# A change to a kernel

A Trainium2 kernel in Tile. Each change is traced through the code before it is run; then its result is given, and at the end why.

## The inputs

From the reference program:

~~~python
D_MODEL = 1024
BATCH = 1
SEQ = 1024
DEPTH = 2
MEM_LEN = 256
BRANCH_WIDTH = D_MODEL // 2
N_BRANCH = 3
DA_QK_DIM = 64
DA_V_DIM = 2 * DA_QK_DIM
DA_WIDTH = BRANCH_WIDTH
DA_HEADS = DA_WIDTH // DA_V_DIM
DA_QK_WIDTH = 2 * DA_HEADS * DA_QK_DIM
RW_HEAD = 64
RW_WIDTH = BRANCH_WIDTH
RW_HEADS = RW_WIDTH // RW_HEAD
RW_DECAY_LORA = 64
RW_AAA_LORA = 64
RW_SHIFT_WIDTH = 3 * RW_WIDTH + RW_DECAY_LORA + RW_AAA_LORA
MU_SPLITS = (RW_WIDTH, 2 * RW_WIDTH, 3 * RW_WIDTH, 3 * RW_WIDTH + RW_DECAY_LORA)
CA_HEADS = 4
CA_WIDTH = BRANCH_WIDTH
CA_HEAD_DIM = CA_WIDTH // CA_HEADS
ROPE_THETA = 500000.0
ROPE_FRAC = 4
Q_BLOCK = 128
NORM_EPS = 1e-6
GN_EPS = 64e-5
IN_SIZES = (
    DA_QK_WIDTH, DA_QK_WIDTH, DA_WIDTH, DA_WIDTH,
    RW_WIDTH, RW_WIDTH, RW_WIDTH, RW_DECAY_LORA, RW_AAA_LORA,
    RW_WIDTH,
    CA_WIDTH, CA_WIDTH,
    N_BRANCH * D_MODEL,
)
IN_WIDTH = sum(IN_SIZES)
IN_SPLITS = tuple(sum(IN_SIZES[:i + 1]) for i in range(len(IN_SIZES) - 1))
def setup_inputs(seed: int = 0) -> dict:
    key = jax.random.key(seed)
    ks = jax.random.split(key, 24)
    L = DEPTH
    n = lambda k, shape, s: s * jax.random.normal(k, shape, jnp.float32)
    return {
        'x': n(ks[0], (BATCH, SEQ, D_MODEL), 1.0),
        'mem': n(ks[1], (BATCH, MEM_LEN, D_MODEL), 1.0),
        'norm_g': 1.0 + n(ks[2], (L, D_MODEL), 0.05),
        'mem_norm_g': 1.0 + n(ks[3], (L, D_MODEL), 0.05),
        'w_in': n(ks[4], (L, D_MODEL, IN_WIDTH), D_MODEL ** -0.5),
        'w_mem_kv': n(ks[5], (L, D_MODEL, 2 * CA_WIDTH), D_MODEL ** -0.5),
        'da_q_norm': 1.0 + n(ks[6], (L, DA_QK_DIM), 0.05),
        'da_k_norm': 1.0 + n(ks[7], (L, DA_QK_DIM), 0.05),
        'da_lambda': n(ks[8], (L, 4, DA_QK_DIM), 0.1),
        'da_subln': 1.0 + n(ks[9], (L, DA_V_DIM), 0.05),
        'rw_mu': jax.random.uniform(ks[10], (L, RW_SHIFT_WIDTH), jnp.float32),
        'rw_w0': -3.0 + n(ks[11], (L, RW_WIDTH), 1.0),
        'rw_w_up': n(ks[12], (L, RW_DECAY_LORA, RW_WIDTH), 0.1),
        'rw_a0': n(ks[13], (L, RW_WIDTH), 0.1),
        'rw_a_up': n(ks[14], (L, RW_AAA_LORA, RW_WIDTH), RW_AAA_LORA ** -0.5),
        'rw_k_k': 0.85 + n(ks[15], (L, RW_WIDTH), 0.05),
        'rw_k_a': 1.0 + n(ks[16], (L, RW_WIDTH), 0.05),
        'rw_r_k': n(ks[17], (L, RW_HEADS, RW_HEAD), 0.1),
        'rw_ln_g': 1.0 + n(ks[18], (L, RW_WIDTH), 0.05),
        'rw_ln_b': n(ks[19], (L, RW_WIDTH), 0.02),
        'ca_q_norm': 1.0 + n(ks[20], (L, CA_HEAD_DIM), 0.05),
        'ca_k_norm': 1.0 + n(ks[21], (L, CA_HEAD_DIM), 0.05),
        'w_branch': n(ks[22], (L, N_BRANCH, BRANCH_WIDTH, D_MODEL), BRANCH_WIDTH ** -0.5),
        'w_out': n(ks[23], (L, D_MODEL, D_MODEL), D_MODEL ** -0.5),
    }
def setup_inputs(seed=0):
    import zlib
    import numpy as np
    out = dict(_drawn_inputs(seed))
    spreads = {}
    factors = {'mem_norm_g': 8.0,
     'da_q_norm': 3.146,
     'da_k_norm': 3.028,
     'da_lambda': 3.619,
     'da_subln': 3.262,
     'rw_a0': 3.156,
     'rw_k_k': 3.698,
     'rw_ln_b': 6.058,
     'ca_q_norm': 8.0,
     'ca_k_norm': 8.0}
    for name, (base, spread) in spreads.items():
        noise = np.random.default_rng([zlib.crc32(name.encode()), seed]).standard_normal(out[name].shape)
        drawn = base * np.exp(spread * noise) if base else spread * noise
        out[name] = __import__('jax').numpy.asarray(drawn.astype(out[name].dtype))
    for name, factor in factors.items():
        out[name] = (out[name] * factor).astype(out[name].dtype)
    return out
~~~

## The kernel

This version passes the check below. Parts that the changes do not touch are left out, as marked.

~~~python
import math
from contextlib import ExitStack
from itertools import islice
import numpy as np
import concourse.bass as bass
import concourse.tile as tile
from concourse import mybir
from concourse._compat import with_exitstack
F32 = mybir.dt.float32
F32R = mybir.dt.float32r
BF16 = mybir.dt.bfloat16
I32 = mybir.dt.int32
# ... lines 13 to 15 left out
P = 128
S = 1024
D = 1024
DEPTH = 2
NK = D // P
M = 256
NT = S // P
C = 64
EPS = 1e-6
# ... lines 25 to 28 left out
T_RWR, T_RWK, T_RWV, T_LORA, T_RWZ = 16, 20, 24, 28, 29
T_CAQ, T_CAZ, T_GATE = 33, 37, 41
N_IN = 65
_sizes = dict(g=8, mg=8, mu=13, w0=4, a0=4, kk=4, ka=4, rk=4, lg=4, lb=4,
              caq=1, cak=1, daq=1, dak=1, sub=1)
PC, _o = {}, 0
for _k, _n in _sizes.items():
    PC[_k] = (_o, _o + _n)
    _o += _n
NPAR = _o
# ... lines 39 to 49 left out
TA, TB = 2, 2
# ... lines 51 to 71 left out
def layout(inp):
    L = DEPTH
    f = {k: np.asarray(v) for k, v in inp.items()}
    def tiles(w):
# ... lines 76 to 82 left out
    par = np.concatenate([
# ... lines 84 to 95 left out
        "w_in": tiles(f["w_in"]),
        "w_mem": tiles(f["w_mem_kv"]),
# ... lines 98 to 103 left out
def trunk(ctx, tc, io, out, layers=DEPTH, dump=None):
    nc = tc.nc
    PSUM, DRAM = bass.MemoryType.PSUM, bass.MemoryType.DRAM
    cp = ctx.enter_context(tc.tile_pool(name="cp", bufs=1))
    lp = ctx.enter_context(tc.tile_pool(name="lp", bufs=1))
    hp = ctx.enter_context(tc.tile_pool(name="hp", bufs=1))
    wp = ctx.enter_context(tc.tile_pool(name="wp", bufs=2))
    tp = ctx.enter_context(tc.tile_pool(name="tp", bufs=2))
    dp = ctx.enter_context(tc.tile_pool(name="dp", bufs=1, space=DRAM))
    pj = ctx.enter_context(tc.tile_pool(name="pj", bufs=2, space=PSUM))
    pa = ctx.enter_context(tc.tile_pool(name="pa", bufs=2, space=PSUM))
    pu = ctx.enter_context(tc.tile_pool(name="pu", bufs=1, space=PSUM))
    pg = ctx.enter_context(tc.tile_pool(name="pg", bufs=3, space=PSUM))
    con = cp.tile([P, NCON], F32, name="con")
    par = cp.tile([P, DEPTH, NPAR], F32, name="par")
# ... lines 119 to 121 left out
    ones = cp.tile([P, 1], F32, name="ones")
# ... lines 123 to 135 left out
    def ttv(o, a, b, op, eng=None):
        (eng or nc.vector).tensor_tensor(o, a, b, op=op)
    def stt(o, a, s, b, op0, op1):
        nc.vector.scalar_tensor_tensor(o, a, s, b, op0=op0, op1=op1)
    def split(hi, lo, src, eng=None):
        nc.scalar.activation(hi, src, AF.Copy)
        ttv(lo, src, hi.bitcast(F32), ALU.subtract, eng)
    def rsqrt(o, ms, n, scale, eps, post=1.0, tag="rs"):
        v = tp.tile([P, 16], F32, name="rs_v", tag=tag + "_v")[:, :n]
        t = tp.tile([P, 16], F32, name="rs_t", tag=tag + "_t")[:, :n]
        i = tp.tile([P, 16], I32, name="rs_i", tag=tag + "_i")[:, :n]
        nc.vector.tensor_scalar(v, ms, scale, eps, op0=ALU.mult, op1=ALU.add)
        nc.vector.tensor_scalar(i, v.bitcast(I32), 1, None, op0=ALU.arith_shift_right)
        nc.vector.tensor_scalar(i, i, -1, 0x5F3759DF, op0=ALU.mult, op1=ALU.add)
        y = i.bitcast(F32)
        for k in range(3):
            ttv(t, y, y, ALU.mult)
            stt(t, t, -0.5, v, ALU.mult, ALU.mult)
            if k < 2:
                stt(y, t, 1.5, y, ALU.add, ALU.mult)
            else:
                stt(o, t, 1.5, y, ALU.add, ALU.mult)
        if post != 1.0:
            nc.vector.tensor_scalar(o, o, post, None, op0=ALU.mult)
    def weight(src, eng=None, wp=wp):
        raw = wp.tile([P, 8 * P], F32, name="w_raw", tag="w_raw", bufs=2)
        hi = wp.tile([P, 8 * P], F32R, name="w_hi", tag="w_hi", bufs=2)
        lo = wp.tile([P, 8 * P], F32R, name="w_lo", tag="w_lo", bufs=2)
        nc.sync.dma_start(raw, src.rearrange("p k c -> p (k c)"))
        split(hi, lo, raw, eng or nc.gpsimd)
        return (hi.rearrange("p (k c) -> p k c", k=src.shape[1]),
                lo.rearrange("p (k c) -> p k c", k=src.shape[1]))
    def product(ps, w, act, nk, cols, toks):
        n = 0
        for k in range(nk):
            for a, b in ((0, 0), (0, 1), (1, 0)):
                nc.tensor.matmul(ps, w[a][:, k, cols], act[b][:, k, toks],
                                 start=n == 0, stop=n == 3 * nk - 1)
                n += 1
    def half(h):
        return slice(h * 512, h * 512 + 512)
    def project(h, l, j, take, eng=None):
        w = weight(io["w_in"][l, j], eng)
        for hf in range(2):
            ps = pj.tile([P, 512], F32, name="ps_pj", tag="pj")
            product(ps, w, h, NK, slice(0, P), half(hf))
            taken(take, hf, ps)
    later = []
    def taken(take, hf, ps):
        old = later[:]
        later.clear()
        take(hf, ps)
        new = later[:]
        later.clear()
        for n, then in old:
            if n > 1:
                later.append((n - 1, then))
            else:
                then()
# ... lines 195 to 200 stand in the diff
    def transpose(o, i):
        nc.tensor.transpose(o, i, ident)
    def token_sums(ps, sq, n, rhs, first=True, last=True):
        c = rhs.shape[-1]
        for j in range(n):
            nc.tensor.matmul(ps[:, j * c:(j + 1) * c], sq[:, j * P:(j + 1) * P], rhs,
                             start=first and j == 0, stop=last, skip_group_check=True)
    def token_sums3(mp, ss, sq, rhs, bufs=2, eng=None):
        rest = mp.tile([P, 512], F32, name="rest", bufs=bufs)
        h3 = [t.bitcast(BF16).rearrange("p (t two) -> p t two", two=2) for t in (sq, rest)]
        ttv(rest, sq, h3[0][:, :, 1], ALU.subtract, eng)
        ttv(h3[1][:, :, 0], rest, h3[1][:, :, 1], ALU.subtract, eng)
        def sums(first, ss=ss):
            c = rhs.shape[-1]
            for i, part in enumerate((h3[0][:, :, 1], h3[1][:, :, 1], h3[1][:, :, 0])):
                for j in range(4):
                    nc.tensor.matmul(ss[:, j * c:(j + 1) * c], part[:, j * P:(j + 1) * P], rhs,
                                     start=first and i == 0 and j == 0, stop=i == 2, skip_group_check=True)
        return sums
    def spread_by_tokens(col, n, c):
        b = tp.tile([P, 512], F32, name="spread", tag="ta", bufs=TA)
        bv = b[:, :n * P].rearrange("p (j c f) -> p j c f", j=n, c=c)
        nc.scalar.copy(bv, col.rearrange("p (j c) -> p j c", c=c).unsqueeze(3).to_broadcast([P, n, c, P // c]))
        return b
    def spread(ps, col, n, c):
        b = spread_by_tokens(col, n, c)
        for j in range(n):
            transpose(ps[:, j * P:(j + 1) * P], b[:, j * P:(j + 1) * P])
    def pcol(l, name, i=0):
        return par[:, l, PC[name][0] + i:PC[name][0] + i + 1]
    y_d = dp.tile([3, 4, P, S], F32, name="y_d")
    z_d = dp.tile([3, 4, P, S], F32, name="z_d")
    kv_d = dp.tile([DEPTH, 8, P, M], F32, name="kv_d")
    x_d = dp.tile([NK, P, S], F32, name="x_d")
# ... lines 235 to 238 left out
    g_d = dp.tile([3, NK, P, S], F32, name="g_d")
    def normed(l, hf, x1, r, rp, hh, hl):
        rb = pg.tile([P, 512], F32, name="ps_rb", tag="g")
        spread(rb, r, 4, 1)
        rbs = rp.tile([P, 512], F32, name="rbs", tag="rbs")
        nc.scalar.copy(rbs, rb)
        yield
        for k in range(NK):
            t = tp.tile([P, 512], F32, name="h_t", tag="tb" if k % 2 else "ta", bufs=TB if k % 2 else TA)
            stt(t, x1[:, k, :], pcol(l, "g", k), rbs, ALU.mult, ALU.mult)
            split(hh[:, k, half(hf)], hl[:, k, half(hf)], t, nc.gpsimd if k % 3 == 2 else nc.vector)
            yield
    def mean_rsqrt(ss, n):
        r = tp.tile([P, 8], F32, name="h_r", tag="h_r")[:, :n]
        rsqrt(r, ss[:, :n], n, 1.0 / D, EPS)
        return r
    def prepare(l):
# ... lines 256 to 262 left out
        def pc(name):
            return par[:, l, PC[name][0]:PC[name][1]]
        q["omu"] = take(13)
        nc.vector.tensor_scalar(q["omu"], pc("mu"), -1.0, 1.0, op0=ALU.mult, op1=ALU.add)
        q["hw0"], q["ha0"] = take(4), take(4)
        nc.vector.tensor_scalar(q["hw0"], pc("w0"), 0.5, None, op0=ALU.mult)
# ... lines 269 to 271 left out
        nc.vector.tensor_scalar(q["oka"], pc("ka"), -0.5, 1.0, op0=ALU.mult, op1=ALU.add)
        q["nkk"] = take(4)
        nc.vector.tensor_scalar(q["nkk"], pc("kk"), -1.0, None, op0=ALU.mult)
        lam_init = 0.8 - 0.6 * math.exp(-0.3 * l)
        q["sub"] = take(1)
        nc.vector.tensor_scalar(q["sub"], pc("sub"), 1.0 - lam_init, None, op0=ALU.mult)
        e2, nlam = take(2), take(1)
        lt = tp.tile([P, 512], F32, name="lam", tag="ta", bufs=TA)
        nc.sync.dma_start(lt[:, :256], io["lam"][l])
        lv = lt[:, :256].rearrange("p (a b d) -> p a b d", a=2, b=2)
        pr = lt[:, 256:384].rearrange("p (a d) -> p a d", a=2)
        ttv(pr, lv[:, :, 0, :], lv[:, :, 1, :], ALU.mult)
        nc.vector.tensor_reduce(e2, pr, axis=AX.X, op=ALU.add)
        nc.scalar.activation(e2, e2, AF.Exp)
        stt(nlam, e2[:, 1:2], -lam_init, e2[:, 0:1], ALU.add, ALU.subtract)
        q["nlam"] = nlam
        return q
    def memory_load(mp):
        mt = mp.tile([P, NK, M], F32, name="mt")
        nc.sync.dma_start(par, io["par"].rearrange("l p n -> p l n"))
# ... lines 292 to 351 stand in the diff
        def take(hf, ps):
            th = tp.tile([P, 512], F32, name="z_t", tag="tb", bufs=TB)
            nc.scalar.activation(th, ps, AF.Tanh, scale=0.5)
            stt(th, th, 1.0, ps, ALU.add, ALU.mult)
            nc.gpsimd.dma_start(z_d[n, i][:, half(hf)], th)
        return take
    def take_gate(n, d):
        def take(hf, ps):
            tg = tp.tile([P, 512], F32, name="z_t", tag="tb", bufs=TB)
            nc.scalar.activation(tg, ps, AF.Tanh, scale=0.5)
            nc.gpsimd.dma_start(g_d[n, d][:, half(hf)], tg)
        return take
    class Dense:
        def __init__(self, h, l):
            self.items, self.done, self.limit, self.gen = [], 0, 0, self.steps(h, l)
        def add(self, j, take):
            self.items.append((j, take))
            return len(self.items)
        def steps(self, h, l):
            ahead = None
            for t, (j, take) in enumerate(self.items):
                w = ahead or weight(io["w_in"][l, j])
                ahead = weight(io["w_in"][l, self.items[t + 1][0]]) if t + 1 < len(self.items) else None
                for hf in range(2):
                    ps = pj.tile([P, 512], F32, name="ps_pj", tag="pj")
                    n = 0
                    for k in range(NK):
                        for a, b in ((0, 0), (0, 1), (1, 0)):
                            nc.tensor.matmul(ps, w[a][:, k, :], h[b][:, k, half(hf)],
                                             start=n == 0, stop=n == 3 * NK - 1)
                            n += 1
                            if n == 3 * NK:
                                taken(take, hf, ps)
                                self.done = t + hf
                            yield
        def fill(self, n):
            for _ in range(n):
                if self.done < self.limit:
                    next(self.gen)
        def until(self, n):
            while self.done < n:
                next(self.gen)
# ... lines 394 to 416 left out
    def lora_weights(l, mp):
        raw = tp.tile([P, 512], F32, name="lo_raw", tag="ta", bufs=TA)
        nc.sync.dma_start(raw, io["lora"][l])
        hi = [mp.tile([P, 512], F32R, name=f"lo_hi{i}") for i in range(2)]
        lo = [mp.tile([P, 512], F32R, name=f"lo_lo{i}") for i in range(2)]
# ... lines 422 to 428 left out
    def rwkv_project(l, q, h, mp, lora, lw, dc, p):
# ... lines 430 to 432 left out
        def tile(hf, n, shape=(P, 512), bufs=2):
            T[hf][n] = mp.tile(list(shape), F32, name="o_" + n, bufs=bufs)
            return T[hf][n]
# ... lines 436 to 442 left out
        def decay(hf):
# ... lines 444 to 450 left out
            ta, kf = tile(hf, "ta"), tile(hf, "kf")
# ... lines 452 to 460 left out
        def store(dst, src, hf):
            t = src.shape[-1] // 2
            nc.gpsimd.dma_start(dst[hf * 2:hf * 2 + 2][:, :, p, :].rearrange("q p t -> p q t"),
                                src.rearrange("p (q t) -> p q t", t=t))
        def take_k(hf, ps):
# ... lines 466 to 469 left out
            sq = mp.tile([P, 512], F32, name="o_t", bufs=2)
            nc.scalar.activation(sq, k, AF.Square, scale=pcol(l, "kk", p))
            sums = token_sums3(mp, ss[:, hf * 8:], sq, hindb, 1, nc.gpsimd)
            def then():
                sums(hf == 0)
                rn = mp.tile([P, 8], F32, name="rn", bufs=2)
                nc.vector.tensor_scalar(rn, ss[:, hf * 8:hf * 8 + 8], 2.0, 2e-24, op0=ALU.mult, op1=ALU.max)
                nc.vector.reciprocal(rn, rn)
                b = tp.tile([P, 512], F32, name="spread", tag="ta", bufs=TA)
                nc.scalar.copy(b.rearrange("p (j f) -> p j f", f=C), rn.unsqueeze(2).to_broadcast([P, 8, C]))
                def then2():
                    rb = pg.tile([P, 512], F32, name="ps_rb", tag="g")
                    for j in range(4):
                        transpose(rb[:, j * P:(j + 1) * P], b[:, j * P:(j + 1) * P])
                    di, dd = t["dn"][:, :, 1:65], t["dd"]
                    ra, kb = tile(hf, "ra", (P, 8, P)), tile(hf, "kb", (P, 8, P), 1)
                    stt(ra[:, :, 64:128], c3(k), q["nkk"][:, p:p + 1], dd[:, :, 0:64], ALU.mult, ALU.mult)
                    stt(k, k, pcol(l, "kk", p), rb, ALU.mult, ALU.mult)
                    stt(k, t["ta"], 1.0, k, ALU.add, ALU.mult)
                    ttv(kb[:, :, 0:64], c3(t["kf"]), di, ALU.mult, nc.gpsimd)
                    ttv(kb[:, :, 64:128], c3(k), di, ALU.mult)
                    store(kb_d, kb.rearrange("p c t -> p (c t)"), hf)
                put_off(then2)
# ... lines 493 to 497 left out
        def take_r(hf, ps):
# ... lines 499 to 504 left out
            def then():
                pb = pg.tile([P, 512], F32, name="ps_bo", tag="g")
                nc.tensor.matmul(pb, bones, r, start=True, stop=True)
                ttv(t["v"], pb, t["v"], ALU.mult)
                store(bv_d, t["v"], hf)
            put_off(then)
        carry = {n: mp.tile([P, 1], F32, name="carry_" + n, bufs=2) for n in "kvr"}
        for hf in range(2):
            decay(hf)
        ss = pu.tile([P, 512], F32, name="ps_ss", tag="u")
        for t, take in ((T_RWK, take_k), (T_RWV, take_v), (T_RWR, take_r)):
            project(h, l, t + p, take)
    def rwkv_run(l, ch, dc, sts, fill):
        heads = [(pr, hd, slice(hd * 64, hd * 64 + 64), slice(pr * P + hd * 64, pr * P + hd * 64 + 64))
                 for pr in range(4) for hd in range(2)]
        def load(qt):
            x = dict(ra=ch.tile([P, 4, 4, P], F32, name="ra", bufs=2), kb=ch.tile([P, 4, 4, P], F32, name="kb"),
                     v=ch.tile([P, 4, 256], F32, name="v"))
            for n, d in (("ra", ra_d), ("kb", kb_d), ("v", v_d)):
                t = x[n]
                nc.sync.dma_start(t if n == "v" else t.rearrange("p q c t -> p q (c t)"), d[qt])
            return x
# ... lines 527 to 531 left out
                    nc.tensor.matmul(ps[:, c * P:(c + 1) * P], x["kb"][hc, pr, c, :], x["ra"][hc, pr, c, :],
                                     start=True, stop=True)
# ... lines 534 to 593 left out
        def begin(x, c):
            a = pa.tile([P, 512], F32, name="ps_a", tag="a")
            nc.tensor.matmul(a[:, 0:1], one.rearrange("p c t -> p (c t)")[:, :P], one[:, 0, 1:2], start=True,
                             stop=False, skip_group_check=True)
            for pr, hd, hc, cols in heads:
                nc.tensor.matmul(a[64:128, cols], x["sc"][0:64, pr, c, hd, 64:128], x["vu"][0:64, pr, c, hc],
                                 start=False, stop=False, skip_group_check=True)
            return a
# ... lines 602 to 698 left out
            sq = mp.tile([P, 512], F32, name="sq", bufs=2)
# ... lines 700 to 702 left out
            def then():
                if hf == 0:
                    x["ss"] = pu.tile([P, 512], F32, name="ps_ss", tag="u")
                sums(hf == 0, x["ss"][:, hf * 4:])
                if hf == 1:
                    rsqrt(x["es"], x["ss"][:, :NT], NT, 1.0 / P, EPS, post=P ** -0.5)
# ... lines 709 to 750 left out
        for hf in range(2):
# ... lines 752 to 757 left out
    def diff_prepare(l, q, mp, rope):
# ... lines 759 to 771 left out
        def taker(n):
            g, ss = x[n], []
            def rest():
# ... lines 775 to 781 left out
                def then():
                    for hf in range(2):
                        rb = pa.tile([P, 512], F32, name="ps_rb", tag="a")
                        for j in range(4):
                            transpose(rb[:, j * P:(j + 1) * P], bs[hf][:, j * P:(j + 1) * P])
                        ttv(g[:, half(hf)], g[:, half(hf)], rb, ALU.mult)
                    rotate(n)
                put_off(then)
            def take(hf, ps):
                sq = mp.tile([P, 512], F32, name="sq", bufs=2)
                nc.scalar.activation(g[:, half(hf)], ps, AF.Identity, scale=pcol(l, "da" + n))
                nc.scalar.activation(sq, ps, AF.Square)
                sums = token_sums3(mp, None, sq, hindb)
                def then():
                    if hf == 0:
                        ss.append(pu.tile([P, 512], F32, name="ps_ss", tag="u"))
                    sums(hf == 0, ss[0][:, hf * 8:])
                    if hf == 1:
                        rest()
                put_off(then)
            return take
        def take_v(hf, ps):
            vt = mp.tile([P, 512], F32, name="dsn", bufs=2)
            nc.scalar.copy(vt, ps)
            def then():
                pt = pa.tile([P, 512], F32, name="ps_t", tag="a")
                for j in range(4):
                    transpose(pt[:, j * P:j * P + P], vt[:, j * P:j * P + P])
                nc.scalar.copy(x["v"][:, hf * 4:hf * 4 + 4, :].rearrange("p t d -> p (t d)"), pt)
            put_off(then)
        return x, dict(k=taker("k"), q=taker("q"), v=take_v)
    def diff_run(l, q, te, mp, identb, negb, kl, i, x, beside):
# ... lines 814 to 818 left out
        rows = (slice(0, 64), slice(64, 128))
        for hf in range(2):
# ... lines 821 to 830 left out
        def scores(t):
# ... lines 832 to 834 left out
            for c in range(2):
                mx = mp.tile([P, 2], F32, name="dmx", bufs=4)
                ls = mp.tile([P, 2], F32, name="dls", bufs=4)
                pss = []
# ... lines 839 to 863 left out
        def finish(t, ee, ll):
# ... lines 865 to 872 left out
            for b in range(nb):
                n = min(4, t + 1 - b * 4)
                pt = pa.tile([P, 512], F32, name="ps_t", tag="a")
# ... lines 876 to 899 left out
        for hf in range(2):
            pt = pa.tile([P, 512], F32, name="ps_t", tag="a")
# ... lines 902 to 906 left out
    def merge(l, h, mp, mg, early):
        steps = [(ni, n, d) for ni, n in enumerate((1, 2, 0)) for d in range(NK)]
        def gate(ni, n, d):
            if (n, d) in early:
                tg = []
                for hf in range(2):
                    tg.append(tp.tile([P, 512], F32, name="tg", tag="tb" if hf else "ta", bufs=TB if hf else TA))
# ... lines 914 to 916 left out
        def project_gate(n, d):
            wg = weight(io["w_in"][l, T_GATE + n * 8 + d])
            tg = []
            for hf in range(2):
                ps = pj.tile([P, 512], F32, name="ps_pj", tag="pj")
                product(ps, wg, h, NK, slice(0, P), half(hf))
                tg.append(tp.tile([P, 512], F32, name="tg", tag="tb" if hf else "ta", bufs=TB if hf else TA))
# ... lines 924 to 928 left out
        ahead = [gate(*steps[0])]
        wnext = branch(0)
        for si, (ni, n, d) in enumerate(steps):
# ... lines 932 to 940 left out
            if si + 1 < len(steps):
                ahead.append(gate(*steps[si + 1]))
            for hf, tg in enumerate(ahead.pop(0)()):
                pb = pg.tile([P, 512], F32, name="ps_b", tag="g")
                k3 = 0
                for i in range(4):
                    for a, b in ((0, yh), (0, yl), (1, yh)):
                        nc.tensor.matmul(pb, wb[a][:, i, (d % 2) * P:(d % 2) * P + P], b[i][:, half(hf)],
                                         start=k3 == 0, stop=k3 == 11)
                        k3 += 1
                if ni == 0:
                    stt(mg[:, d, half(hf)], tg, 1.0, pb, ALU.add, ALU.mult)
                else:
                    stt(tg, tg, 1.0, pb, ALU.add, ALU.mult)
                    ttv(mg[:, d, half(hf)], mg[:, d, half(hf)], tg, ALU.add)
    def project_out(l, mp, mg, hnext):
        last = l == layers - 1
        hh, hl = hnext
        for hf in range(2):
            for k in range(NK):
                split(hh[:, k, half(hf)], hl[:, k, half(hf)], mg[:, k, half(hf)], nc.vector)
        for hf in range(2):
            x1 = mp.tile([P, NK, 512], F32, name="x1", bufs=2)
            ss = pg.tile([P, 512], F32, name="ps_ss", tag="g")
            for d in range(NK):
                w = weight(io["w_out"][l, d], nc.vector)
                xo = mp.tile([P, 512], F32, name="xo", bufs=3)
                nc.sync.dma_start(xo, (io["xT"] if l == 0 else x_d)[d][:, half(hf)])
                ps = pj.tile([P, 512], F32, name="ps_pj", tag="pj")
                product(ps, w, hnext, NK, slice(0, P), half(hf))
                stt(x1[:, d, :], ps, 0.25, xo, ALU.mult, ALU.add)
                nc.gpsimd.dma_start((out if last else x_d)[d][:, half(hf)], x1[:, d, :])
                if not last:
                    sq = mp.tile([P, 512], F32, name="sq", bufs=2)
                    nc.scalar.activation(sq, x1[:, d, :], AF.Square)
                    if d == 0:
                        acc = sq
                    elif d < NK - 1:
                        s2 = mp.tile([P, 512], F32, name="acc", bufs=2)
                        ttv(s2, acc, sq, ALU.add, nc.gpsimd)
                        acc = s2
                    if d >= NK - 2:
                        token_sums(ss, acc if d < NK - 1 else sq, 4, ones, first=d == NK - 2, last=d == NK - 1)
                if hf == 1:
# ... lines 985 to 1019 stand in the diff
        early = set()
        def gate():
            g = queue.pop(0)
            early.add(g)
            return T_GATE + g[0] * 8 + g[1], take_gate(*g)
        dense = Dense(h, l)
        units = {}
        def lazy(*name):
            return lambda hf, ps: units[name](hf, ps)
        silus = [(T_CAZ + i, take_silu(2, i)) for i in range(4)] + [(T_DAZ + i, take_silu(0, i)) for i in range(4)]
        for i in range(EARLY):
            dense.add(*gate())
            if i % 3 == 0 and i:
                for _ in range(min(2, len(silus))):
                    dense.add(*silus.pop(0))
        assert not silus
        n_ca = []
        for i in range(4):
            n_ca.append(dense.add(T_CAQ + i, lazy("c", i)))
        for i in range(2):
            n_ca.append(dense.add(*gate()))
        with tc.tile_pool(name="st", bufs=1) as sp:
            sts = [(sp.tile([P, 4, P], F32, name=f"st{i}"), sp.tile([P, 4, 64], F32, name=f"sk{i}")) for i in range(2)]
            for st, _ in sts:
# ... lines 1044 to 1062 stand in the diff
                dense.until(n_ca[0] - 1)
        with tc.tile_pool(name="kvp", bufs=1) as kp, tc.tile_pool(name="cap", bufs=2) as mp, \
                tc.manual_schedule(engines={mybir.EngineType.PE}):
            kT = kp.tile([P, 4, M], F32, name="kT")
            vm = kp.tile([P, 4, 2, P], F32, name="vm")
            nc.sync.dma_start(kT, kv_d[l, 0:4].rearrange("j p m -> p j m"))
            nc.sync.dma_start(vm.rearrange("p j t d -> p (j t d)"), kv_d[l, 4:8].rearrange("j p m -> p j m"))
            us = []
            for i in range(2):
                x, units["c", i] = cross_queries(mp)
                us.append(x)
                dense.until(n_ca[i])
            for i in range(4):
                if i < 2:
                    x, units["c", i + 2] = cross_queries(mp)
                    us.append(x)
                dense.limit = n_ca[i + 2]
                cross_run(mp, kT, vm, i, us[i], dense.fill)
                dense.until(n_ca[i + 2])
            run_later()
        with tc.tile_pool(name="dte", bufs=1) as te, tc.tile_pool(name="atp", bufs=2) as mp:
            att = mp.tile([P, 2 * S], F32, name="att", bufs=1)
            nc.sync.dma_start(att, io["att"][:, :2 * S])
            neg = tp.tile([P, 512], F32, name="neg", tag="ta", bufs=TA)[:, :P]
            nc.sync.dma_start(neg, io["att"][:, 2 * S:])
            identb = mp.tile([P, P], BF16, name="identb", bufs=1)
            negb = mp.tile([P, P], BF16, name="negb", bufs=1)
            nc.scalar.copy(identb, ident)
            nc.scalar.copy(negb, neg)
            rot = {n: mp.tile([P, S], F32, name="rot_" + n, bufs=1) for n in "kq"}
            for n in "kq":
                nc.gpsimd.memset(rot[n], 0.0)
            rope = (att[:, :S], att[:, S:], rot)
            kl = [mp.tile([P, S], F32R, name=f"dkl{c}", bufs=1) for c in range(2)]
            for c, b in enumerate((slice(64, 128), slice(0, 64))):
                nc.gpsimd.memset(kl[c][b, :].bitcast(F32), 0.0)
            def prepare_head(i):
                x, takes = diff_prepare(l, q, mp, rope)
                for n, tl in (("v", T_DAV), ("k", T_DAK), ("q", T_DAQ)):
                    project(h, l, tl + i, takes[n])
                return x
            def gates(n):
                for _ in range(n):
                    project(h, l, *gate())
# ... lines 1107 to 1109 left out
            for i in range(4):
                ahead = prepare_head(i + 1) if i < 3 else None
                diff_run(l, q, te, mp, identb, negb, kl, i, unit, lambda: gates(FD[i]))
                unit = ahead
        with tc.tile_pool(name="mgp", bufs=1) as mp1:
            mg = mp1.tile([P, NK, S], F32, name="mg")
            with tc.tile_pool(name="mep", bufs=1) as mp:
# ... lines 1117 to 1120 left out
            with tc.tile_pool(name="oup", bufs=1) as mp:
                project_out(l, mp, mg, hn)
            h = hn
def kernel(**inputs):
# ... lines 1125 to 1127 left out
    arrays, io = {}, {}
    for name, a in layout(inputs).items():
        arrays[f"in_{name}_dram"] = a
        io[name] = nc.dram_tensor(f"in_{name}_dram", a.shape, F32, kind="ExternalInput").ap()
# ... lines 1132 to 1136 left out
~~~

## The check

Each version is built for the chip and then run in the instruction-level simulator with its race detector on. The run must end, and the outputs must be finite and agree with the reference within bounds. A version can fail by a data race, a semaphore race, a deadlock, NaN or inf, wrong values, a read of memory that it has not written, or a refusal by the build. The simulator fills memory that was never written with NaN and refuses most reads of bytes that still belong to an earlier tile. Tile gives a tile its slot at its first write; tiles of one tag take their slots in the order in which the code first writes them, while other ready work may be reordered; a deadlock over slots is found when the kernel is built.

## Change 1, to the kernel above

~~~diff
--- before.py
+++ after.py
@@ -195,6 +195,11 @@
         later.extend(new)
     def put_off(then, n=1):
         later.append((n, then))
+    def in_steps(gen, n=2):
+        def then():
+            if next(gen, then) is not then:
+                put_off(then, n)
+        put_off(then)
     def run_later():
         while later:
             later.pop(0)[1]()
@@ -292,60 +297,60 @@
         nc.sync.dma_start(mt, io["memT"])
         nc.sync.dma_start(con, io["con"])
         return mt
-    def memory_norm(mp, mt):
-        ss = pg.tile([P, 512], F32, name="ps_ss", tag="g")
-        acc = tp.tile([P, 512], F32, name="acc", tag="ta", bufs=TA)[:, :M]
+    def memory_norm(kb, mp, mt):
+        acc = mp.tile([P, 512], F32, name="acc")[:, :M]
         for k in range(NK):
-            sq = tp.tile([P, 512], F32, name="sq", tag="tb", bufs=TB)[:, :M]
-            nc.scalar.activation(acc if k == 0 else sq, mt[:, k, :], AF.Square)
+            sq = acc if k == 0 else mp.tile([P, 512], F32, name="sq", bufs=2)[:, :M]
+            nc.scalar.activation(sq, mt[:, k, :], AF.Square)
             if k > 0:
                 ttv(acc, acc, sq, ALU.add)
+            yield
+        ss = pg.tile([P, 512], F32, name="ps_ss", tag="g")
         token_sums(ss, acc, 2, ones)
-        r = tp.tile([P, 2], F32, name="m_r", tag="m_r")
-        rsqrt(r, ss[:, :2], 2, 1.0 / D, EPS)
-        rb = pg.tile([P, 512], F32, name="ps_rb", tag="g")
-        spread(rb, r, 2, 1)
-        rbs = mp.tile([P, M], F32, name="m_rb")
-        nc.scalar.copy(rbs, rb[:, :M])
-        return rbs
+        yield
+        r2 = kb.tile([P, 4], F32, name="m_r2")
+        rsqrt(r2[:, 0:2], ss[:, :2], 2, 1.0 / D, EPS)
+        ttv(r2[:, 2:4], r2[:, 0:2], r2[:, 0:2], ALU.mult)
+        yield r2
     def memory(mp, l, mt):
         mh = mp.tile([P, NK, M], F32R, name="mh", bufs=2)
         ml = mp.tile([P, NK, M], F32R, name="ml", bufs=2)
-        for k in range(NK):
+        def step(k):
             g = pcol(l, "mg", k)
             nc.scalar.activation(mh[:, k, :], mt[:, k, :], AF.Copy, scale=g)
             stt(ml[:, k, :], mt[:, k, :], g, mh[:, k, :].bitcast(F32), ALU.mult, ALU.subtract)
-        return mh, ml
-    def memory_kv(mp, m, rbs, l, ahead=()):
-        kv = mp.tile([P, 8, M], F32, name="kv", bufs=2)
-        for j in range(8):
-            with tc.high_priority():
-                w = ahead[j] if j < len(ahead) else weight(io["w_mem"][l, j], nc.gpsimd)
-            ps = pj.tile([P, 512], F32, name="ps_pj", tag="pj")[:, :M]
-            product(ps, w, m, NK, slice(0, P), slice(0, M))
-            with tc.high_priority():
-                nc.scalar.copy(kv[:, j, :], ps)
-            ttv(kv[:, j, :], kv[:, j, :], rbs, ALU.mult)
-        return kv
-    def memory_store(l, kv):
+        return (mh, ml), step
+    def memory_store(mp, l, kv, r2, gqk):
+        for jj in range(2):
+            sq = mp.tile([P, 512], F32, name="sq", bufs=2)
+            nc.scalar.activation(sq, kv[:, jj * 2:jj * 2 + 2, :].rearrange("p j m -> p (j m)"), AF.Square)
+            if jj == 0:
+                first = sq
+        yield
         ss = pg.tile([P, 512], F32, name="ps_ss", tag="g")
         for jj in range(2):
-            sq = tp.tile([P, 512], F32, name="sq", tag="ta", bufs=TA)
-            nc.scalar.activation(sq, kv[:, jj * 2:jj * 2 + 2, :].rearrange("p j m -> p (j m)"), AF.Square)
-            token_sums(ss[:, jj * 4:], sq, 4, ones, first=jj == 0)
-        r = tp.tile([P, 8], F32, name="m_r", tag="m_r")
-        rsqrt(r, ss[:, :8], 8, 1.0 / P, EPS)
+            token_sums(ss[:, jj * 4:], (first, sq)[jj], 4, ones, first=jj == 0)
+        r = mp.tile([P, 8], F32, name="m_r", bufs=2)
+        rv = r.rearrange("p (j t) -> p j t", t=2)
+        ttv(rv, ss[:, :8].rearrange("p (j t) -> p j t", t=2), r2[:, 2:4].unsqueeze(1).to_broadcast([P, 4, 2]), ALU.mult)
+        rsqrt(r, r, 8, 1.0 / P, EPS)
+        ttv(rv, rv, r2[:, 0:2].unsqueeze(1).to_broadcast([P, 4, 2]), ALU.mult)
+        yield
         for jj in range(2):
             rb = pg.tile([P, 512], F32, name="ps_rb", tag="g")
             spread(rb, r[:, jj * 4:jj * 4 + 4], 4, 1)
             js = slice(jj * 2, jj * 2 + 2)
             stt(kv[:, js, :].rearrange("p j m -> p (j m)"), kv[:, js, :].rearrange("p j m -> p (j m)"),
                 gqk[:, l:l + 1], rb, ALU.mult, ALU.mult)
+            yield
         for j in range(4, 8, 2):
             pt = pg.tile([P, 512], F32, name="ps_t", tag="g")
             for t in range(4):
                 transpose(pt[:, t * P:(t + 1) * P], kv[:, j + t // 2, (t % 2) * P:(t % 2) * P + P])
-            nc.vector.tensor_copy(kv[:, j:j + 2, :].rearrange("p j m -> p (j m)"), pt)
+            kvt = kv[:, j:j + 2, :].rearrange("p j (t d) -> p j t d", t=2)
+            for t in range(2):
+                nc.scalar.activation(kvt[:, :, t, :], pt.rearrange("p (j t d) -> p j t d", j=2, t=2)[:, :, t, :], AF.Copy,
+                                     scale=r2[:, t:t + 1])
         for j in (0, 4):
             nc.gpsimd.dma_start(kv_d[l, j:j + 4].rearrange("j p m -> p j m"), kv[:, j:j + 4, :])
     def take_silu(n, i):
@@ -985,35 +990,163 @@
                     list(islice(steps, 1 if d < NK - 1 else None))
             steps = iter(()) if last else normed(l + 1, hf, x1, mean_rsqrt(ss, 4), mp, *hnext)
         list(steps)
+    class Halves:
+        def __init__(self):
+            self.t = {}
+        def add(self, hf):
+            self.t[hf] = hp.tile([P, NK, 512], F32R, name=f"hl{hf}", tag=f"hl{hf}")
+        def __getitem__(self, at):
+            p, k, toks = at
+            hf = toks.start // 512
+            return self.t[hf][p, k, toks.start - hf * 512:toks.stop - hf * 512]
     def new_h():
-        return (hp.tile([P, NK, S], F32R, name="hh", tag="hh"), hp.tile([P, NK, S], F32R, name="hl", tag="hl"))
-    h = new_h()
-    with tc.tile_pool(name="mem", bufs=1) as mm, tc.tile_pool(name="x0", bufs=2) as mp:
-        x1s = [mp.tile([P, NK, 512], F32, name="x1") for _ in range(2)]
-        with tc.high_priority():
-            w0 = [weight(io["w_mem"][0, j], nc.gpsimd) for j in range(2)]
-            mt = memory_load(mm)
-            for hf in range(2):
-                for k in range(0, NK, 2):
-                    nc.sync.dma_start(x1s[hf][:, k:k + 2, :],
-                                      io["xT"][k:k + 2].rearrange("k p s -> p k s")[:, :, half(hf)])
-            gqk = cp.tile([P, DEPTH], F32, name="gqk")
-            ttv(gqk, par[:, :, PC["caq"][0]], par[:, :, PC["cak"][0]], ALU.mult)
-            parts = [memory(mm, 0, mt)]
-            for hf in range(2):
-                acc = mp.tile([P, 512], F32, name="acc")
+        hl = Halves()
+        for hf in range(2):
+            hl.add(hf)
+        return hp.tile([P, NK, S], F32R, name="hh", tag="hh"), hl
+    def first_silus(h, ws):
+        for hf in range(2):
+            for p in range(2):
+                ps = pj.tile([P, 512], F32, name="ps_pj", tag="pj")
+                product(ps, ws[p], h, NK, slice(0, P), half(hf))
+                take_silu(1, p)(hf, ps)
+    def begin(kb):
+        xs = [hp.tile([P, NK, 512], F32, name="x_0", tag="hl1")]
+        h = (hp.tile([P, NK, S], F32R, name="hh", tag="hh"), Halves())
+        hh, hl = h
+        hl.add(0)
+        with tc.tile_pool(name="mem", bufs=1) as mm, tc.tile_pool(name="x0", bufs=2) as mp:
+            with tc.high_priority(), tc.manual_schedule(
+                    engines={mybir.EngineType.PE, mybir.EngineType.DVE, mybir.EngineType.Activation}):
+                xs.append(mp.tile([P, NK, 512], F32, name="x_1", bufs=1))
+                tiles = [(l, j) for l in range(layers) for j in range(8)]
+                raws, ws, pss = {}, {}, {}
+                def load(s):
+                    raws[s] = wp.tile([P, 8 * P], F32, name="w_raw", tag="w_raw", bufs=2) if s % 3 < 2 else                         mp.tile([P, 8 * P], F32, name="m_raw", bufs=1)
+                    nc.sync.dma_start(raws[s], io["w_mem"][tiles[s][0], tiles[s][1]].rearrange("p k c -> p (k c)"))
+                def w_hi(s):
+                    if s < len(tiles):
+                        ws[s] = [wp.tile([P, 8 * P], F32R, name="w_" + n, tag="w_" + n, bufs=2) if s % 3 < 2 else
+                                 mp.tile([P, 8 * P], F32R, name="m_" + n, bufs=1) for n in ("hi", "lo")]
+                        nc.scalar.activation(ws[s][0], raws[s], AF.Copy)
+                def w_lo(s):
+                    if s < len(tiles):
+                        ttv(ws[s][1], raws[s], ws[s][0].bitcast(F32), ALU.subtract)
+                        if 5 <= s + 3 < len(tiles):
+                            load(s + 3)
+                            if s + 3 in (5, 7, 9, 10):
+                                load_x(1, (5, 7, 9, 10).index(s + 3) * 2)
+                def load_x(hf, k):
+                    nc.sync.dma_start(xs[hf][:, k:k + 2, :], io["xT"][k:k + 2].rearrange("k p s -> p k s")[:, :, half(hf)])
+                def tile_product(s):
+                    l, j = tiles[s]
+                    w = [t.rearrange("p (k c) -> p k c", k=NK) for t in ws[s]]
+                    pss[s] = (pg.tile([P, 512], F32, name="ps_m", tag="g") if s % 2 else
+                              pj.tile([P, 512], F32, name="ps_pj", tag="pj"))[:, :M]
+                    product(pss[s], w, parts[l][0], NK, slice(0, P), slice(0, M))
+                def tile_copy(s):
+                    l, j = tiles[s]
+                    nc.scalar.copy(kvs[l][:, j, :], pss[s])
+                load(0)
+                load(1)
+                mt = memory_load(mm)
+                load_x(0, 0)
+                load_x(0, 2)
+                load(2)
+                load_x(0, 4)
+                load_x(0, 6)
+                w_hi(0)
+                w_lo(0)
+                load(3)
+                w_hi(1)
+                w_lo(1)
+                load(4)
+                gqk = cp.tile([P, DEPTH], F32, name="gqk")
+                ttv(gqk, par[:, :, PC["caq"][0]], par[:, :, PC["cak"][0]], ALU.mult)
+                parts = [memory(mm, l, mt) for l in range(layers)]
+                kvs = [kb.tile([P, 8, M], F32, name="kv", bufs=2) for _ in range(layers)]
+                accs = [mp.tile([P, 512], F32, name="acc") for _ in range(2)]
+                ht = {}
+                rs, steps = [None, None], [None, None]
+                def square(hf, k):
+                    sq = accs[hf] if k == 0 else mp.tile([P, 512], F32, name="sq", bufs=2)
+                    nc.scalar.activation(sq, xs[hf][:, k, :], AF.Square)
+                    if k:
+                        ttv(accs[hf], accs[hf], sq, ALU.add)
+                def sums(hf):
+                    rs[hf] = pa.tile([P, 512], F32, name="ps_x", tag="a")
+                    token_sums(rs[hf], accs[hf], 4, ones)
+                def chain(hf):
+                    rs[hf] = spread_by_tokens(mean_rsqrt(rs[hf], 4), 4, 1)
+                def spread_r(hf):
+                    rb = pg.tile([P, 512], F32, name="ps_rb", tag="g")
+                    for j in range(4):
+                        transpose(rb[:, j * P:(j + 1) * P], rs[hf][:, j * P:(j + 1) * P])
+                    rs[hf] = mp.tile([P, 512], F32, name="rbs", bufs=1)
+                    nc.scalar.copy(rs[hf], rb)
+                def scaled(hf, k):
+                    t = ht[hf, k] = tp.tile([P, 512], F32, name="h_t", tag="tb" if k % 2 else "ta", bufs=TB if k % 2 else TA)
+                    stt(t, xs[hf][:, k, :], pcol(0, "g", k), rs[hf], ALU.mult, ALU.mult)
+                    nc.scalar.activation(hh[:, k, half(hf)], t, AF.Copy)
+                def low(hf, k):
+                    ttv(hl[:, k, half(hf)], ht.pop((hf, k)), hh[:, k, half(hf)].bitcast(F32), ALU.subtract)
                 for k in range(NK):
-                    sq = mp.tile([P, 512], F32, name="sq", bufs=3)
-                    nc.scalar.activation(acc if k == 0 else sq, x1s[hf][:, k, :], AF.Square)
-                    if k:
-                        ttv(acc, acc, sq, ALU.add)
-                ss = pa.tile([P, 512], F32, name="ps_x", tag="a")
-                token_sums(ss, acc, 4, ones)
-                list(normed(0, hf, x1s[hf], mean_rsqrt(ss, 4), mp, *h))
-        rbs = memory_norm(mm, mt)
-        parts += [memory(mm, l, mt) for l in range(1, layers)]
-        for l in range(layers):
-            memory_store(l, memory_kv(mm, parts[l], rbs, l, () if l else w0))
+                    parts[0][1](k)
+                w_hi(2)
+                square(0, 0)
+                def second_half():
+                    hl.add(1)
+                    for k in range(NK):
+                        scaled(1, k)
+                        if k:
+                            low(1, k - 1)
+                        yield
+                    low(1, NK - 1)
+                second = second_half()
+                todo = [[] for _ in tiles]
+                for s in range(len(tiles)):
+                    if s != 1:
+                        todo[s] += [lambda s=s: w_lo(max(2, s + 1))]
+                    if s < 3:
+                        todo[s] += [lambda k=k: square(0, k) for k in ((1, 2, 3), (4, 5), (6, 7))[s]]
+                    k = s - 4
+                    if 0 <= k < NK:
+                        todo[s] += [lambda k=k: square(1, k)]
+                    if s in (3, 4, 5):
+                        todo[s] += [lambda k=k: parts[1][1](k) for k in ((0, 1, 2, 3), (4, 5), (6, 7))[s - 3]]
+                    if s == 3:
+                        todo[s] += [lambda: sums(0), lambda: chain(0)]
+                    if s:
+                        todo[s] += [lambda s=s: s < len(tiles) - 1 and tile_copy(s - 1), lambda s=s: w_hi(s + 2)]
+                    if s == 4:
+                        todo[s] += [lambda: spread_r(0)]
+                    if 0 <= k < NK:
+                        todo[s] += [lambda k=k: scaled(0, k)]
+                        if k:
+                            todo[s] += [lambda k=k: low(0, k - 1)]
+                    for n, do in (
+                                  (11, lambda: sums(1)), (12, lambda: low(0, 7)), (12, lambda: chain(1)),
+                                  (13, lambda: spread_r(1))):
+                        if s == n:
+                            todo[s].append(do)
+                for s in range(13, len(tiles)):
+                    todo[s] += [lambda: list(islice(second, 2))]
+                rwz = []
+                todo[14].append(lambda: rwz.append(weight(io["w_in"][0, T_RWZ], nc.vector)))
+                for s in range(len(tiles)):
+                    tile_product(s)
+                    for do in todo[s]:
+                        do()
+                tile_copy(len(tiles) - 2)
+                rwz.append(weight(io["w_in"][0, T_RWZ + 1], nc.vector))
+                tile_copy(len(tiles) - 1)
+                list(second)
+                first_silus(h, rwz)
+            r2 = list(memory_norm(kb, mp, mt))[-1]
+        return h, lambda l: memory_store(kb, l, kvs[l], r2, gqk)
+    kb = tc.tile_pool(name="kvb", bufs=1, side="right")
+    kvb = kb.__enter__()
+    h, store = begin(kvb)
     for l in range(layers):
         q = prepare(l)
         queue = ORDER[:]
@@ -1044,19 +1177,19 @@
                 nc.gpsimd.memset(st, 0.0)
             dc = sp.tile([P, 4, 16], F32, name="dc")
             with tc.tile_pool(name="rwj", bufs=2) as mp:
-                ws = [weight(io["w_in"][l, T_RWZ + p]) for p in range(2)]
-                for hf in range(2):
-                    for p in range(2):
-                        ps = pj.tile([P, 512], F32, name="ps_pj", tag="pj")
-                        product(ps, ws[p], h, NK, slice(0, P), half(hf))
-                        take_silu(1, p)(hf, ps)
+                if l:
+                    first_silus(h, [weight(io["w_in"][l, T_RWZ + p]) for p in range(2)])
+                else:
+                    in_steps(step for i in range(layers) for step in store(i))
                 lora = lora_weights(l, mp)
                 lw = lora_inputs(l, q, h, mp, mp)
+                project(h, l, T_RWZ + 2, take_silu(1, 2))
                 for p in range(4):
                     rwkv_project(l, q, h, mp, lora, lw, dc, p)
-                    if p >= 2:
-                        project(h, l, T_RWZ + p, take_silu(1, p))
+                project(h, l, T_RWZ + 3, take_silu(1, 3))
                 run_later()
+                if l == 0:
+                    kb.__exit__(None, None, None)
             with tc.tile_pool(name="ch", bufs=1) as ch, tc.manual_schedule(engines={mybir.EngineType.PE}):
                 dense.limit = n_ca[0] - 1
                 rwkv_run(l, ch, dc, sts, dense.fill)
~~~

### Trace

1. Hunks, in order:
   - `in_steps` queues a generator on `later`.
   - The hunk over `memory_norm`, `memory` and `memory_store` drops the `rbs` scaling of kv. The per-token factor now sits in `r2` [P,4]. Buffers are `acc`, `sq`, `m_r`, `m_r2`, and PSUM tag `g`.
   - `Halves` splits `hl` into tags `hl0` and `hl1`. `x_0` (F32, 16 KiB) borrows `hl1`.
   - `begin` runs 16 memory weight tiles, the first norm and four silu products in manual order on PE, DVE and Activation.
   - Pool `kvb` on the right side lives until the end of layer 0's `rwj`.
   - The layer loop drives the stores through `in_steps` and moves the projections `T_RWZ+2` and `T_RWZ+3`.

2. `in_steps`: `next(gen, then) is not then` gives None while steps remain and `then` at exhaustion, so it stops. `taken` saves `old`, runs `take`, saves `new`, then runs the old entries. A re-queued step therefore lands in `later` before `later.extend(new)`. Each layer's `memory_store` yields four times and ends with a tail. `run_later` loops `while later`, so anything left, tails included, is executed before `kb.__exit__`. The `kv_d` writes are thus emitted before the `kT` and `vm` loads, which Tile orders as DRAM read after write.

3. Arithmetic of k. kv is now raw. For a token, the old value was r·kv, normalised by rsqrt(mean(r²kv²)+eps). The new code multiplies the sums by `r2[:, 2:4]` (r²), applies `rsqrt(r, r, 8, 1.0 / P, EPS)`, then multiplies by `r2[:, 0:2]`. That is the same quantity. Column layout: `sq` is 2 heads × 256 tokens, so the four token blocks are head·2+t, which matches `"p (j t) -> p j t", t=2`. Does aliasing output and input in `rsqrt` hurt? `v` is formed from `ms` first, and `o` is written only at k=2, so no. `ttv(rv, ss...)` has one PSUM input, and the other is in SBUF.

4. Arithmetic of v. The transpose block index t in 0..3 reads head `j + t // 2`, token half `t % 2`. So `pt` is (j t d), with partition = token. `kvt[:, :, t, :]` takes `scale=r2[:, t:t+1]`, the token factor of that half. The write covers kv bytes that the four transposes read, which is tracked as write after read. The outputs are F32 in SBUF.

5. Weight slots in `begin`. Raw: tiles 0,1 in `wp`, 2 in `m_raw`, 3,4 in `wp`, 5 in `m_raw`. `load(3)` follows `w_hi(0)`, `w_lo(0)`; `load(4)` follows those of tile 1. Afterwards `load(s + 3)` stands after `w_lo(s)`, and `w_hi(s)` is earlier: `w_hi(2)` before the loop, `w_hi(3)` at trip 1, `w_lo(3)` at trip 2. The slot to be reused has always had its readers emitted.
   Hi/lo: `w_hi(s+2)` reuses the slot of tile s-1, whose product is emitted at trip s-1. Trip 0: `w_lo(2)`. Trip 1 skips it, since tile 2 is done. Trip 2: `w_lo(3)`, before product 3. Middle trip 7: `w_lo(8)`, `w_hi(9)`, into the slot of tile 6. Last: `w_hi(15)` at trip 13, `w_lo(15)` at trip 14, and calls with 16 are guarded.

6. Tail weights. `rwz[0]` at the end of trip 14 takes raw slot 13 (read at trips 11 and 12) and hi/lo slot 13 (product emitted). `rwz[1]`, after the loop, takes the slots of tile 15, whose product has been emitted. No slot cycle arises.

7. PSUM slots. Even tiles use `pj` (2), odd ones `g` (3). `tile_copy(s-1)` comes at trip s, so product s finds tile s-2 copied. At trip 15 the copy is skipped, and `tile_copy(14)` and `tile_copy(15)` follow the loop, before `first_silus` asks for `pj`. At trips 4 and 13 `ps_rb` takes a third `g` slot and is read at once. `sums(0)` and `sums(1)` use `pa`. Does an instruction in program order ever wait for a later one? None was found.

8. The borrowed `hl1`. `x_0` is read by `square(0, k)` in trips 0 to 2 and by `scaled(0, k)` in trips 4 to 11. The first write to the new `hl1` is `low(1, 0)` in trip 13. All readers stand earlier, and the slot release orders them. Half 1 reads `xs[1]`, loaded with loads 5, 7, 9 and 10, at trips 0, 3, 5 and 6; `square(1, 0)`, `(1, 2)`, `(1, 4)`, `(1, 6)` are at trips 4, 6, 8 and 10. Every byte is written first.

9. Temporaries. `rbs` with bufs=1: the last reader for half 0 is `scaled(0, 7)` at trip 11, and it is rewritten at trip 13. The `ta` spread of `chain(1)` at trip 12 meets at most one other live tile. `low(0, 7)` at trip 12 precedes it. The generator `second` gives steps 1,2 / 3,4 / 5,6 in trips 13 to 15, and `list(second)` finishes it before `first_silus`.
   `parts[1]` steps run in trips 3 to 5; product 8 is the first reader.

10. `Halves.__getitem__` with `half(1)`: start 512, stop 1024, giving 0:512 of tile 1. `product`, `Dense`, `normed` and `project_out` all index with three items and one half. How `lora_inputs` slices `h` is in omitted lines.

11. Interleaving in `rwj`. The store steps that allocate `ss`, `rb` or `pt`, and with `rb` the `ta` spread, consume them in that step. `take_k` holds one `b` (tag `ta`) between `then` and `then2`. For half 1, `then2` of half 0 is queued ahead of `then` of half 1, so no two `b` are held there and the second slot serves the store. `first` and `sq` are two tiles in two slots, both freed by `token_sums`.

12. Space. Initial phase before: `mem` 58,368 + `x0` 47,104 = 105,472 bytes. After: `mem` 8,192 + 32,768 = 40,960. `x0`: 16,384 + 12,288 + 4,096 + 4,096 + 2,048 = 38,912; `memory_norm` shares its `acc` and `sq`. `kvb` is about 20,560. The sum is about 100,432, which is smaller. In layer 0's `rwj`, `kvb` adds about 20 KiB to a pool whose tiles are largely omitted, so that total cannot be formed.

13. Pool life. `kvb` is opened before the layer loop on the right and closed inside `rwj`, so it is not in the left nesting order. `r2` and `kvs` are both in it, and any of their accesses still queued are flushed by `run_later()` just above the exit. The names `kb`, `store` and `begin` in the inner functions are local there and shadow nothing needed.

14. Weighing: no fault follows from the printed lines. The riskiest new access is the write of `hl1` over `x_0`; `second_half` starting at trip 13, after `scaled(0, 7)` at trip 11, closes it. The remaining doubt is the space in `rwj` with `kvb` open, and the omitted uses of `h`. The forecast is that the version passes.

Verdict before the run: it passes the check (chance of passing: 78 in 100).

### Result

The version passed the check. It also gave the right result on a Trainium2 chip.

## Why change 1 passed

A near version was refused by the build:

~~~text
ValueError: Not enough space for pool "x0" with 50 kb per partition, max_allocated=0 in MemoryType.SB. There was 47.15625 kb per partition left
  Pool allocated at kernel.py:999
  line 1237, in kernel: trunk(tc, io, out)
~~~

From that version to this one (the hunks that bear on the fault; 3 others are left out):

~~~diff
--- before.py
+++ after.py
@@ -301,5 +301,5 @@
         acc = mp.tile([P, 512], F32, name="acc")[:, :M]
         for k in range(NK):
-            sq = acc if k == 0 else mp.tile([P, 512], F32, name="sq", bufs=3)[:, :M]
+            sq = acc if k == 0 else mp.tile([P, 512], F32, name="sq", bufs=2)[:, :M]
             nc.scalar.activation(sq, mt[:, k, :], AF.Square)
             if k > 0:
@@ -991,21 +991,42 @@
             steps = iter(()) if last else normed(l + 1, hf, x1, mean_rsqrt(ss, 4), mp, *hnext)
         list(steps)
+    class Halves:
+        def __init__(self):
+            self.t = {}
+        def add(self, hf):
+            self.t[hf] = hp.tile([P, NK, 512], F32R, name=f"hl{hf}", tag=f"hl{hf}")
+        def __getitem__(self, at):
+            p, k, toks = at
+            hf = toks.start // 512
+            return self.t[hf][p, k, toks.start - hf * 512:toks.stop - hf * 512]
     def new_h():
-        return (hp.tile([P, NK, S], F32R, name="hh", tag="hh"), hp.tile([P, NK, S], F32R, name="hl", tag="hl"))
+        hl = Halves()
+        for hf in range(2):
+            hl.add(hf)
+        return hp.tile([P, NK, S], F32R, name="hh", tag="hh"), hl
+    def first_silus(h, ws):
+        for hf in range(2):
+            for p in range(2):
+                ps = pj.tile([P, 512], F32, name="ps_pj", tag="pj")
+                product(ps, ws[p], h, NK, slice(0, P), half(hf))
+                take_silu(1, p)(hf, ps)
     def begin(kb):
-        h = new_h()
+        xs = [hp.tile([P, NK, 512], F32, name="x_0", tag="hl1")]
+        h = (hp.tile([P, NK, S], F32R, name="hh", tag="hh"), Halves())
         hh, hl = h
-        xs = [hh[:, :, half(hf)].bitcast(F32) for hf in range(2)]
+        hl.add(0)
         with tc.tile_pool(name="mem", bufs=1) as mm, tc.tile_pool(name="x0", bufs=2) as mp:
             with tc.high_priority(), tc.manual_schedule(
                     engines={mybir.EngineType.PE, mybir.EngineType.DVE, mybir.EngineType.Activation}):
+                xs.append(mp.tile([P, NK, 512], F32, name="x_1", bufs=1))
                 tiles = [(l, j) for l in range(layers) for j in range(8)]
                 raws, ws, pss = {}, {}, {}
                 def load(s):
-                    raws[s] = mp.tile([P, 8 * P], F32, name="m_raw", bufs=3)
+                    raws[s] = wp.tile([P, 8 * P], F32, name="w_raw", tag="w_raw", bufs=2) if s % 3 < 2 else                         mp.tile([P, 8 * P], F32, name="m_raw", bufs=1)
                     nc.sync.dma_start(raws[s], io["w_mem"][tiles[s][0], tiles[s][1]].rearrange("p k c -> p (k c)"))
                 def w_hi(s):
                     if s < len(tiles):
-                        ws[s] = [mp.tile([P, 8 * P], F32R, name=f"m_w{i}", bufs=3) for i in range(2)]
+                        ws[s] = [wp.tile([P, 8 * P], F32R, name="w_" + n, tag="w_" + n, bufs=2) if s % 3 < 2 else
+                                 mp.tile([P, 8 * P], F32R, name="m_" + n, bufs=1) for n in ("hi", "lo")]
                         nc.scalar.activation(ws[s][0], raws[s], AF.Copy)
                 def w_lo(s):
@@ -1049,5 +1070,5 @@
                 rs, steps = [None, None], [None, None]
                 def square(hf, k):
-                    sq = accs[hf] if k == 0 else mp.tile([P, 512], F32, name="sq", bufs=3)
+                    sq = accs[hf] if k == 0 else mp.tile([P, 512], F32, name="sq", bufs=2)
                     nc.scalar.activation(sq, xs[hf][:, k, :], AF.Square)
                     if k:
@@ -1062,5 +1083,5 @@
                     for j in range(4):
                         transpose(rb[:, j * P:(j + 1) * P], rs[hf][:, j * P:(j + 1) * P])
-                    rs[hf] = mp.tile([P, 512], F32, name="rbs")
+                    rs[hf] = mp.tile([P, 512], F32, name="rbs", bufs=1)
                     nc.scalar.copy(rs[hf], rb)
                 def scaled(hf, k):
~~~

The place where the near version broke is SBUF space while `begin` holds `kvb`, `mem` and `x0` together. The near version's message asks 50 kb for `x0` with 47.15625 kb left. Its lines add up to that: `m_raw` 3 × 4, two `m_w` tags 3 × 4 each, `acc` 2 × 2, `sq` 3 × 2, `rbs` 2 × 2, so 12 + 24 + 4 + 6 + 4 = 50.

This version sends two of every three weight tiles to the `w_raw`, `w_hi` and `w_lo` slots that `wp` already has (`if s % 3 < 2`). One slot each of `m_raw`, `m_hi` and `m_lo` remains, 12 kb. With `acc` 4, `sq` 4, `rbs` 2 and the new `x_1` 16, `x0` needs 38 kb. `hl0` and `hl1` together equal the old `hl`, so likely 9.15625 kb stay free.

The sharing adds order risks, and the code closes them. `x_0` lies in tag `hl1`; its last reader, `scaled(0, 7)` at trip 11, precedes the first `hl1` write, `low(1, 0)` at trip 13. `w_hi(s + 2)` comes after product s-1, whose slot it takes. The deciding rule, that a pool must fit in what is left of the partition, is the message's; the sizes come from the code.

The trace in hindsight. The forecast was right. Step 12 decided it: its 38,912 bytes are exactly 38 kb, and 40,960 and 105,472 recount correctly. Steps 5 to 9 close the slot order.

Step 8 is false in one place: "`square(0, k)` in trips 0 to 2". `square(0, 0)` stands before the loop, and only k = 1 to 7 run in those trips; the order it supports still holds.

Step 10 left the slicing in `lora_inputs` open, and step 12 left the total of `rwj` with `kvb` open, both for omitted lines. The pass settles both for this build: the kernel fits and gives right values, on the chip as well.

To carry over. When a change adds tiles to a pool opened beside others, add up tag by tag size times `bufs`. If the space comes from sharing another tag's slot, find the last reader of the old tile and the first write of the new one in program order.
